# A change to a kernel

A Trainium2 kernel in Tile. Each change is traced through the code before it is run; then its result is given, and at the end why.

## The inputs

From the reference program:

~~~python
D_MODEL = 1024
BATCH = 1
SEQ = 1024
DEPTH = 2
DEC_BATCH = 8
DEC_SEQ = 8
PAST_LEN = 8192
PAGE_SIZE = 128
N_MIXERS = 2
N_A_LAYERS = (DEPTH + 1) // 2
N_B_LAYERS = DEPTH // 2
D_RNN = D_MODEL
RG_BLOCKS = 16
RG_BW = D_RNN // RG_BLOCKS
CONV_W = 4
RG_C = 8.0
GLA_HEADS = 4
GLA_DK = D_MODEL // 2
GLA_DV = D_MODEL
GLA_HK = GLA_DK // GLA_HEADS
GLA_HV = GLA_DV // GLA_HEADS
GLA_RANK = 16
GLA_TAU = 16.0
GLA_CHUNK = 64
GLA_IN = 2 * GLA_DK + 2 * GLA_DV + GLA_RANK
N_MEM = 256
XA_HEADS = 4
XA_HD = D_MODEL // XA_HEADS
D_FF = 4 * D_MODEL
EPS = 1e-6
kernel_name = "hybrid_rglru_gla_memxattn_step"
~~~

The reference program's inputs, by name, type and shape:

~~~text
x_prompt: float32 [1, 1024, 1024]
x_sample: float32 [8, 8, 1024]
mem_prompt: float32 [1, 256, 1024]
state_rglru_h: float32 [1, 8, 1024]
state_rglru_conv: float32 [1, 8, 3, 1024]
state_gla_S: float32 [1, 8, 4, 128, 256]
cache_mem_k: float32 [2, 8, 256, 4, 256]
cache_mem_v: float32 [2, 8, 256, 4, 256]
norm_mix_g: float32 [2, 1024]
norm_xa_g: float32 [2, 1024]
norm_mem_g: float32 [2, 1024]
norm_mlp_g: float32 [2, 1024]
final_norm_g: float32 [1024]
rg_w_in: float32 [1, 1024, 2048]
rg_conv_w: float32 [1, 4, 1024]
rg_conv_b: float32 [1, 1024]
rg_w_a: float32 [1, 16, 64, 64]
rg_b_a: float32 [1, 1024]
rg_w_x: float32 [1, 16, 64, 64]
rg_b_x: float32 [1, 1024]
rg_lambda: float32 [1, 1024]
rg_w_out: float32 [1, 1024, 1024]
gla_w_in: float32 [1, 1024, 3088]
gla_w_a2: float32 [1, 16, 512]
gla_b_a: float32 [1, 512]
gla_norm_g: float32 [1, 256]
gla_w_out: float32 [1, 1024, 1024]
xa_wq: float32 [2, 1024, 1024]
xa_wk: float32 [2, 1024, 1024]
xa_wv: float32 [2, 1024, 1024]
xa_wo: float32 [2, 1024, 1024]
mlp_w1: float32 [2, 1024, 4096]
mlp_w2: float32 [2, 4096, 1024]
~~~

## The kernel

This version passes the check below. Parts that the changes do not touch are left out, as marked.

~~~python
import types
from contextlib import ExitStack
import concourse.bass as bass
import concourse.tile as tile
from concourse import mybir
from concourse.masks import make_identity
F32 = mybir.dt.float32
R32 = mybir.dt.float32r
U8 = mybir.dt.uint8
AF = mybir.ActivationFunctionType
OP = mybir.AluOpType
AX = mybir.AxisListType
D = 1024
NK = D // 128
EPS = 1e-6
COL = [0, 384, 768]
WID = [384, 384, 320]
PRO = [384, 384, 256]
NC = len(COL)
# ... lines 20 to 22 left out
MAXW = max(WID)
V_MIX, V_XA, V_MEM, V_MLP, V_FIN = 0, 2, 4, 6, 8
# ... lines 25 to 27 left out
def f32(ap):
    return ap.bitcast(F32)
def strided(ap, dims):
    return bass.AP(tensor=ap.tensor, offset=ap.offset, ap=[list(ap.ap[0])] + [list(d) for d in dims])
class Step:
    def __init__(self, tc, a, ctx):
        self.tc, self.nc, self.a, self.ctx = tc, tc.nc, a, ctx
        pool = lambda name, bufs=1, **kw: ctx.enter_context(tc.tile_pool(name=name, bufs=bufs, **kw))
        self.cp = pool("const")
        self.xp = pool("resid")
        self.wp = pool("weights")
        self.hp = pool("hidden")
        self.sp = pool("small")
        self.pp = pool("psum", space=bass.MemoryType.PSUM)
# ... lines 42 to 48 stand in the diff
        self.wide_out = False
        self.normed = [None] * NC
        self.rstd_done = [None] * NC
    def ps(self, tag, bufs):
        return self.pp.tile([128, 512], F32, name=tag, tag=tag, bufs=bufs)
    def pa(self):
        return self.ps("pa", 2)
# ... lines 56 to 59 left out
    def small(self, tag, cols, bufs=4):
        return self.sp.tile([128, cols], F32, name=tag, tag=tag, bufs=bufs)
    def new_phase(self, name, more_raw=0):
# ... lines 63 to 67 left out
        self.ph = self.phase_stack.enter_context(self.tc.tile_pool(name=name, bufs=1))
    def t(self, tag, shape, dtype=F32, bufs=1):
        return self.ph.tile(shape, dtype, name=tag, tag=tag, bufs=bufs)
    def mm3(self, out, lh, ll, rh, rl, first, last):
        mm = self.nc.tensor.matmul
        mm(out, lh, rh, start=first, stop=False)
        mm(out, lh, rl, start=False, stop=False)
        self.last_mm = mm(out, ll, rh, start=False, stop=last)
    def unit_list(self):
        a, u = self.a, []
        def cols(w, c0):
            for half in range(2):
                u.append(("in", w[half * 512:half * 512 + 512, c0:c0 + 256].rearrange("(k p) m -> p k m", p=128)))
        def pair(w, c0, c1):
            for half in range(2):
                r = slice(half * 512, half * 512 + 512)
                u.append(("two", (w[r, c0:c0 + 128].rearrange("(k p) m -> p k m", p=128),
                                  w[r, c1:c1 + 128].rearrange("(k p) m -> p k m", p=128))))
        def rows(w, r0):
            for i in range(2):
                u.append(("out", w[r0 + i * 128:r0 + i * 128 + 128, :]))
# ... lines 89 to 112 left out
    def pump(self, loads=None, also=None):
        nc = self.nc
        while True:
            moved = False
            n = self.n_load
            own = "raw" not in self.raw_at.values()
            more = n < self.phase_end and list(self.raw_at.values()).count("more") < self.more_raw
            if n < len(self.units) and (own or more) and (loads is None or n < loads):
                self.raw_at[n] = "raw" if own else "more"
                if own:
                    raw = self.wp.tile([128, 1024], F32, name="raw", tag="raw", bufs=1)
                else:
                    raw = self.t("raw", [128, 1024], F32, self.more_raw)
                kind, src = self.units[n]
                if kind == "in":
                    v = raw.rearrange("p (k m) -> p k m", k=4)
                    step = 2 if loads is not None else 4
                    for k in range(0, 4, step):
                        nc.sync.dma_start(v[:, k:k + step, :], src[:, k:k + step, :])
                        if loads is not None:
                            also.pop(0)()
                elif kind == "two":
                    v = raw.rearrange("p (k m) -> p k m", k=4)
                    nc.sync.dma_start(v[:, :, :128], src[0])
                    nc.sync.dma_start(v[:, :, 128:], src[1])
                else:
                    nc.sync.dma_start(raw, src)
                self.raws[n] = raw
# ... lines 141 to 143 left out
            if n < self.n_load and loads is None and (n < self.RING or n - self.RING in self.freed):
                raw = self.raws.pop(n)
                del self.raw_at[n]
                hi = self.wp.tile([128, 1024], R32, name="whi", tag="whi", bufs=self.RING)
                lo = self.wp.tile([128, 1024], R32, name="wlo", tag="wlo", bufs=self.RING)
                cols = 512 if n < 2 else 1024
                for i in range(0, 1024, cols):
                    o = slice(i, i + cols)
                    nc.scalar.copy(hi[:, o], raw[:, o])
                    nc.vector.tensor_sub(lo[:, o], raw[:, o], f32(hi[:, o]))
# ... lines 154 to 158 left out
    def get(self):
        out = []
        self.pump()
        for _ in range(2):
            n = self.n_get
            assert n in self.ready, (n, self.n_split, self.n_load)
            hi, lo = self.ready.pop(n)
            out.append((n, hi, lo))
            self.n_get += 1
        return out
    def free(self, us):
# ... lines 170 to 202 stand in the diff
                    k = half * 4 + kk
                    self.mm3(p[m][:, :w], hv[:, kk, ms], lv[:, kk, ms], self.xh[c][:, k, :], self.xl[c][:, k, :],
                             k == 0, k == 7)
        return p
    def gemm_tok(self, us, c, t0, tw, out):
        for half, (_, hi, lo) in enumerate(us):
            hv, lv = (t.rearrange("p (k m) -> p k m", k=4) for t in (hi, lo))
            for kk in range(4):
                k = half * 4 + kk
                xs = slice(t0, t0 + tw)
                mm = self.nc.tensor.matmul
                mm(out, self.xh[c][:, k, xs], hv[:, kk, :], start=k == 0, stop=False)
                mm(out, self.xh[c][:, k, xs], lv[:, kk, :], start=False, stop=False)
                mm(out, self.xl[c][:, k, xs], hv[:, kk, :], start=False, stop=k == 7)
    def gemm_out(self, us, hT, c, norm=None, last=False):
        nc, w = self.nc, WID[c]
# ... lines 219 to 224 stand in the diff
                o = p[:, (m - m0) * w:(m - m0 + 1) * w]
                for i, (_, hi, lo) in enumerate(us):
                    self.mm3(o, hi[:, ms], lo[:, ms], hh[:, i, :w], hl[:, i, :w], i == 0, i == 1)
            x = self.x[c][:, m0:m0 + per, :]
            nc.vector.tensor_add(x, x, p[:, :per * w].rearrange("p (m t) -> p m t", m=per))
            if norm is not None:
                for m in range(m0, m0 + per):
                    self.norm_tile(c, m, norm)
                    if norm == V_FIN and c:
                        self.between[c, m]()
        if last:
# ... lines 236 to 238 left out
    def queue_out(self, us, hT, c, norm):
        self.pend.append(lambda: self.gemm_out(us, hT, c, norm, c == NC - 1))
    def hidden(self):
        hh = self.hp.tile([128, 2, MAXW], R32, name="hh", tag="hh", bufs=2)
        hl = self.hp.tile([128, 2, MAXW], R32, name="hl", tag="hl", bufs=2)
        return hh, hl
    def norm_tile(self, c, m, norm):
        nc, w = self.nc, WID[c]
        x = self.x[c][:, m, :]
        if m == 0:
            self.acc[c] = self.sp.tile([128, MAXW], F32, name="acc", tag="acc", bufs=2)
            nc.scalar.activation(self.acc[c][:, :w], x, AF.Square)
        else:
            sq = self.sp.tile([128, MAXW], F32, name="sq", tag="sq", bufs=2)
            nc.scalar.activation(sq[:, :w], x, AF.Square)
            self.last_acc = (nc.vector if m % 4 == 3 and (c, norm) != (1, V_FIN) else nc.gpsimd).tensor_add(self.acc[c][:, :w], self.acc[c][:, :w], sq[:, :w])
        g = self.vec[:, m, norm:norm + 1]
        if norm == V_FIN:
            if self.on_pool(c, m):
                nc.scalar.activation(x, x, AF.Copy, scale=g)
        else:
            nc.scalar.activation(self.xh[c][:, m, :], x, AF.Copy, scale=g)
            nc.vector.scalar_tensor_tensor(self.xl[c][:, m, :], x, g, f32(self.xh[c][:, m, :]),
                                           op0=OP.mult, op1=OP.subtract)
# ... lines 263 to 271 stand in the diff
    def inv_rms(self, out, ms, rows, cols):
        nc = self.nc
        t = self.small("irms", 4)
        r, cs = out[:rows], slice(0, cols)
        nc.scalar.activation(t[:rows, cs], ms, AF.Ln, bias=self.eps[:rows, :])
        nc.scalar.activation(r, t[:rows, cs], AF.Exp, scale=-0.5)
        u = self.small("irms2", 4)
        nc.vector.scalar_tensor_tensor(u[:rows, cs], ms, EPS, r, op0=OP.add, op1=OP.mult)
        nc.vector.tensor_mul(u[:rows, cs], u[:rows, cs], r)
        nc.vector.tensor_scalar(u[:rows, cs], u[:rows, cs], -0.5, 1.5, op0=OP.mult, op1=OP.add)
        nc.vector.tensor_mul(r, r, u[:rows, cs])
    def rstd_sum(self, c, norm):
        nc, w = self.nc, WID[c]
        acc, r = self.acc[c][:, :w], self.rstd[c]
# ... lines 286 to 292 stand in the diff
            nc.scalar.copy(ah, acc)
            nc.vector.tensor_sub(al, acc, f32(ah))
            self.in_order(nc.tensor.matmul(p, self.ones_r, ah, start=True, stop=False))
            nc.tensor.matmul(p, self.ones_r, al, start=False, stop=True)
        nc.scalar.activation(r, p, AF.Ln, bias=self.eps)
        nc.scalar.activation(r, r, AF.Exp, scale=-0.5)
        u = self.sp.tile([128, MAXW], F32, name="nu", tag="acc", bufs=2)[:, :w]
        nc.vector.scalar_tensor_tensor(u, p, EPS, r, op0=OP.add, op1=OP.mult)
# ... lines 301 to 307 stand in the diff
            self.finish(c)
    def rstd_col(self, c, norm):
        nc = self.nc
        p = self.pm()
        for i, (j, t0, tw) in enumerate(TILES[c]):
            nc.tensor.matmul(p[:tw, i:i + 1], self.rstd[c][:, t0:t0 + tw], self.ident[:, 0:1], start=True, stop=True)
        j0, n = TILES[c][0][0], len(PTILES[c])
        nc.vector.tensor_copy(self.rtok[:, j0:j0 + n], p[:, 0:n])
        if c == NC - 1:
            nc.vector.tensor_copy(self.rtok[:64, 8:9], p[:64, n:n + 1])
        self.rstd_done[c] = norm
    def in_order(self, mm):
        if self.last_mm is not None:
            self.tc.add_manual_dep(mm.ins, self.last_mm.ins.name, mybir.DependencyInfo(
                mybir.DependencyClass.NoSync, mybir.DependencyReason.DATA), reason="order")
    def tok_sum(self, c):
        nc = self.nc
        p = self.pm()
        for i, (j, t0, tw) in enumerate(TILES[c]):
            mm = nc.tensor.matmul(p[:tw, i:i + 1], self.acc[c][:, t0:t0 + tw], self.ones, start=True, stop=True)
            if i == 0:
                self.in_order(mm)
        j0, n = TILES[c][0][0], len(PTILES[c])
        self.inv_rms(self.rtok[:, j0:j0 + n], p[:, 0:n], 128, n)
    def tok_row(self, c):
        nc, w = self.nc, WID[c]
        p = self.pm()
        for i, (j, t0, tw) in enumerate(TILES[c]):
            mm = nc.tensor.transpose(p[:, t0:t0 + tw], self.rtok[:tw, j:j + 1].to_broadcast([tw, 128]), self.ident[:tw, :tw])
            if i == 0:
                self.in_order(mm)
        nc.scalar.copy(self.rstd[c], p[:, :w])
    def on_pool(self, c, m):
        return c < 2 and m % (4, 2)[c] == 0
    def piece(self, c, m):
        nc, w = self.nc, WID[c]
        x = self.x[c][:, m, :]
        if self.on_pool(c, m):
            nc.gpsimd.tensor_mul(x, x, self.rstd[c])
        else:
            mul = nc.vector.scalar_tensor_tensor(x, x, self.vec[:, m, V_FIN:V_FIN + 1], self.rstd[c], op0=OP.mult, op1=OP.mult)
            if c == 1:
                self.tc.add_manual_dep(mul.ins, self.last_acc.ins.name, mybir.DependencyInfo(
                    mybir.DependencyClass.NoSync, mybir.DependencyReason.DATA), reason="order")
        if m % 2:
            nc.sync.dma_start(self.a.yT[:, m - 1:m + 1, COL[c]:COL[c] + w], self.x[c][:, m - 1:m + 1, :])
    def last_pieces(self):
        do = lambda m: lambda: self.piece(0, m)
        no = lambda: None
        first = [no, lambda: self.tok_row(0), no, do(0), do(1), do(2), do(4), do(3)]
        then = [do(5), no, do(6), no, lambda: self.tok_sum(1), do(7), lambda: self.tok_row(1), no]
        self.between = {(c, m): fn for c, fns in ((1, first), (2, then)) for m, fn in enumerate(fns)}
# ... lines 360 to 365 stand in the diff
            self.tc.add_manual_dep(load.ins, ins.ins.name, mybir.DependencyInfo(
                mybir.DependencyClass.NoSync, mybir.DependencyReason.DATA), reason="table")
    def consts(self):
        nc, a, cp = self.nc, self.a, self.cp
        self.ident = cp.tile([128, 128], F32, name="ident")
        make_identity(nc, self.ident)
        self.ones_r = cp.tile([128, 128], R32, name="ones_r")
# ... lines 373 to 377 left out
        self.rtok = cp.tile([128, 9], F32, name="rtok")
        self.vec = cp.tile([128, NK, V_N], F32, name="vec")
        nc.sync.dma_start(self.vec, a.vec)
        self.table()
        self.x = [self.xp.tile([128, NK, WID[c]], F32, name=f"x{c}") for c in range(NC)]
        self.xh = [self.xp.tile([128, NK, WID[c]], R32, name=f"xh{c}") for c in range(NC)]
        self.xl = [self.xp.tile([128, NK, WID[c]], R32, name=f"xl{c}") for c in range(NC)]
        self.rstd = [self.xp.tile([128, WID[c]], F32, name=f"rstd{c}") for c in range(NC)]
        self.acc = [None] * NC
    def mem_kv(self):
        nc, a = self.nc, self.a
        self.new_phase("kv", 2)
        memT = self.t("memT", [128, NK, 256])
        piece = lambda k: lambda: nc.sync.dma_start(memT[:, k:k + 2, :], a.memT[:, k:k + 2, :])
        piece(0)()
        self.pump(2, [piece(2), piece(4), piece(6), lambda: None])
        hi = [self.t("mh", [128, NK, 256], R32), self.xh[NC - 1]]
        lo = [self.t("ml", [128, NK, 256], R32), self.xl[NC - 1]]
        def parts(l, k):
            g = self.vec[:, k, V_MEM + l:V_MEM + l + 1]
            h = hi[l][:, k, :256]
            nc.scalar.activation(h, memT[:, k, :], AF.Copy, scale=g)
            nc.vector.scalar_tensor_tensor(lo[l][:, k, :256], memT[:, k, :], g, f32(h), op0=OP.mult, op1=OP.subtract)
        for k in range(NK):
            parts(0, k)
        acc = self.sp.tile([128, MAXW], F32, name="acc", tag="acc", bufs=2)[:, :256]
        nc.scalar.activation(acc, memT[:, 0, :], AF.Square)
        for k in range(1, NK):
            sq = self.sp.tile([128, MAXW], F32, name="sq", tag="sq", bufs=2)[:, :256]
# ... lines 407 to 410 left out
        def mem_rms():
# ... lines 412 to 416 left out
            for mt in range(2):
                nc.tensor.transpose(p[:, mt * 128:mt * 128 + 128], rs[:, mt:mt + 1].to_broadcast([128, 128]), self.ident)
            nc.scalar.copy(rsb, p[:, :256])
        tiles = [(c, m) for c in range(NC) for m in range(NK)]
        def fill(n, cs=NC - 1):
            for _ in range(n):
                if not tiles or tiles[0][0] >= cs:
                    break
                c, m = tiles.pop(0)
# ... lines 426 to 428 left out
                if m == NK - 1:
                    self.norm_end(c, V_MIX)
        n = 0
        for l in range(2):
            for is_v in range(2):
                for h in range(4):
# ... lines 435 to 439 left out
                    for half, (_, wh, wl) in enumerate(us):
                        hv, lv = (t.rearrange("p (k m) -> p k m", k=4) for t in (wh, wl))
                        for m in range(2):
                            sl = slice(m * 128, m * 128 + 128)
                            for kk in range(4):
                                first, last = half == 0 and kk == 0, half == 1 and kk == 3
                                xh, xl = hi[l][:, half * 4 + kk, :256], lo[l][:, half * 4 + kk, :256]
                                o = p[m][:, :256]
                                if is_v:
                                    mm = nc.tensor.matmul
                                    mm(o, xh[:, sl], hv[:, kk, :], start=first, stop=False)
                                    mm(o, xh[:, sl], lv[:, kk, :], start=False, stop=False)
                                    mm(o, xl[:, sl], hv[:, kk, :], start=False, stop=last)
                                else:
                                    self.mm3(o, hv[:, kk, sl], lv[:, kk, sl], xh, xl, first, last)
# ... lines 455 to 457 left out
                    s = self.hp.tile([128, 2, MAXW], F32, name="kvo", tag="hl" if n % 2 else "hh", bufs=2)[:, :, :256]
                    for m in range(2):
                        if is_v:
                            nc.scalar.activation(s[:, m, :], p[m][:, :256], AF.Copy, scale=rs[:, m:m + 1])
                        else:
                            nc.vector.tensor_mul(s[:, m, :], p[m][:, :256], rsb)
                    nc.gpsimd.dma_start((a.mem_v if is_v else a.mem_kT)[l, h].rearrange("(t p) c -> p t c", p=128), s)
# ... lines 465 to 472 stand in the diff
        for m in range(0, NK, 4):
            nc.sync.dma_start(self.x[c][:, m:m + 4, :], a.xT[:, m:m + 4, COL[c]:COL[c] + WID[c]])
    def rg_consts(self):
        nc = self.nc
        lam = self.vec[:, :, V_LAM]
        t = lambda n: self.cp.tile([128, 8], F32, name=n)
# ... lines 479 to 481 left out
        nc.scalar.activation(e, e, AF.Exp, scale=-1.0)
# ... lines 483 to 495 left out
    def rg_gate_w(self, g):
        nc, a = self.nc, self.a
        hi = self.t("gwh", [128, 2, 2, 128], R32)
        lo = self.t("gwl", [128, 2, 2, 128], R32)
        for f in range(2):
            raw = self.sp.tile([128, MAXW], F32, name="gw", tag="sq", bufs=2)
            w = raw[:, :256].rearrange("p (q j) -> p q j", q=2)
            nc.gpsimd.memset(raw[:, :256], 0.0)
# ... lines 504 to 506 left out
            nc.scalar.copy(hi[:, f], w)
            nc.vector.tensor_sub(lo[:, f], w, f32(hi[:, f]))
        return hi, lo
    def rg(self, next_norm):
# ... lines 511 to 513 left out
        self.stage = self.t("stage", [128, NK, 36])
        xc, xcs = {}, {}
        def Y(us, us_o, g, c):
# ... lines 517 to 520 left out
            z = self.t("gy", [128, 2, MAXW], F32, 2)[:, :, :w]
            for f in range(2):
                nc.vector.tensor_mul(z[:, f], p[f][:, :w], self.rstd[c])
# ... lines 524 to 526 left out
            nc.vector.tensor_mul(z, z, xc.pop(c)[:, :, :w])
            hT = self.hidden()
            nc.scalar.copy(hT[0][:, :, :w], z)
            nc.vector.tensor_sub(hT[1][:, :, :w], z, f32(hT[0][:, :, :w]))
            self.queue_out(us_o, hT, c, next_norm if g == 3 else None)
        def X(us, g, c):
            self.need(c, V_MIX)
            p = self.gemm_in(us, c)
            self.need_rstd(c, V_MIX)
# ... lines 536 to 538 left out
            xc[c] = self.t("xc", [128, 2, MAXW], F32, 2)
            todo = []
            for f in range(2):
                ff = 2 * g + f
                s = self.t("xs", [128, 3 + MAXW], F32, 2)
# ... lines 544 to 547 left out
                nc.vector.tensor_mul(s[:, 3:3 + pw], p[f][:, :pw], self.rstd[c][:, :pw])
                nc.gpsimd.tensor_copy(halo[:, f, :], s[:, pw:pw + 3])
                parts = [(lambda j, s=s: s[:, j:j + pw], xc[c][:, f, :pw])]
                if c == NC - 1:
                    sv = s[:, 259:347].rearrange("p (b t) -> p b t", b=8)
                    nc.gpsimd.tensor_copy(sv[:, :, 0:3], self.vec[:, ff, V_CS:V_CS + 24].rearrange("p (b j) -> p b j", b=8))
                    nc.vector.tensor_mul(sv[:, :, 3:11], p[f][:, 256:320].rearrange("p (b t) -> p b t", b=8),
                                         self.rstd[c][:, 256:320].rearrange("p (b t) -> p b t", b=8))
                    parts.append((lambda j, sv=sv: sv[:, :, j:j + 8], xc[c][:, f, 256:320].rearrange("p (b t) -> p b t", b=8)))
                    nc.gpsimd.tensor_copy(self.stage[:, ff, 0:24].rearrange("p (b j) -> p b j", b=8), sv[:, :, 8:11])
                    nc.gpsimd.tensor_copy(self.stage[:, ff, 24:27], s[:, 256:259])
                todo.append((ff, parts))
# ... lines 560 to 566 left out
            ch = self.t("xch", [128, 2, MAXW], R32, 1)
            cl = self.t("xcl", [128, 2, MAXW], R32, 1)
            nc.scalar.copy(ch[:, :, :w], xc[c][:, :, :w])
            nc.vector.tensor_sub(cl[:, :, :w], xc[c][:, :, :w], f32(ch[:, :, :w]))
            xcs[c] = (ch, cl)
        def G(gw, g, c):
            w = WID[c]
            gh, gl = gw
            ch, cl = xcs.pop(c)
            h = xc[c][:, :, :w]
            r, i, e = (self.t(n, [128, 2, MAXW])[:, :, :w] for n in ("rt", "it", "et"))
# ... lines 578 to 583 left out
            for f in range(2):
                sc = slice(2 * g + f, 2 * g + f + 1)
                nc.scalar.activation(e[:, f], r[:, f], AF.Exp, scale=self.m8[:, sc])
                nc.scalar.activation(r[:, f], r[:, f], AF.Tanh, scale=self.p8[:, sc])
            for f in range(2):
                q = self.t("xs", [128, 3 + MAXW], F32, 2)[:, :w]
# ... lines 590 to 605 left out
            else:
                st = self.stage[:, 2 * g:2 * g + 2, :]
                nc.gpsimd.tensor_copy(st[:, :, 35], h[:, :, 255])
                nc.gpsimd.tensor_copy(st[:, :, 27:35], h[:, :, 256:320].rearrange("p f (b t) -> p f b t", b=8)[:, :, :, 7])
        for g in range(4):
            self.pop()
            us_x = self.get()
# ... lines 613 to 636 stand in the diff
        norm = V_MLP + l
        self.new_phase(f"mlp{l}", 1)
        self.wide_out = True
        for g in range(16):
            if g == 15:
                self.wide_out = False
            ua = ub = None
            outs = []
            for c in range(NC):
# ... lines 646 to 651 left out
                    self.free(ua)
                self.need_rstd(c, norm)
                hh, hl = self.hidden()
                r = self.t("r", [128, 2, MAXW], F32, 2)[:, :, :w]
                for f in range(2):
                    nc.vector.scalar_tensor_tensor(r[:, f], p[f][:, :w], 0.0, self.rstd[c], op0=OP.max, op1=OP.mult)
# ... lines 658 to 664 stand in the diff
                self.queue_out(ub, (hh, hl), c, next_norm if g == 15 else None)
    def xattn(self, l, next_norm):
        nc, a = self.nc, self.a
        norm = V_XA + l
        self.new_phase(f"xa{l}")
        qs = self.t("qs", [128, 2, 8, 32])
        nc.gpsimd.memset(qs, 0.0)
        st = {}
        def split(ch, cl, src):
            nc.scalar.copy(ch, src)
            nc.vector.tensor_sub(cl, src, f32(ch))
        def load(src, tag="kvt", bufs=8):
            t = self.t(tag, [128, 2, 256], F32, bufs)
            nc.sync.dma_start(t, src.rearrange("(t p) c -> p t c", p=128))
            return t
        def load_split(src, tag):
            raw = load(src, "kvr", 1)
            hi = self.t(tag + "h", [128, 2, 256], R32)
            lo = self.t(tag + "l", [128, 2, 256], R32)
            split(hi, lo, raw)
            return hi, lo
        def Q(h, c):
# ... lines 687 to 691 left out
            self.need_rstd(c, norm)
            pw = PRO[c]
            q = self.t("q", [128, 2, MAXW])[:, :, :pw]
            for f in range(2):
                nc.vector.scalar_tensor_tensor(q[:, f, :], p[f][:, :pw], 1.0 / 16.0, self.rstd[c][:, :pw],
                                               op0=OP.mult, op1=OP.mult)
                if c == NC - 1:
                    v8 = lambda ap: ap.rearrange("p (b t) -> p b t", b=8)
                    nc.vector.scalar_tensor_tensor(qs[:, f, :, 0:8], v8(p[f][:, 256:320]), 1.0 / 16.0,
                                                   v8(self.rstd[c][:, 256:320]), op0=OP.mult, op1=OP.mult)
            qh = self.t("qh", [128, 2, MAXW], R32)[:, :, :pw]
            ql = self.t("ql", [128, 2, MAXW], R32)[:, :, :pw]
# ... lines 704 to 716 left out
        def scores(h, c):
# ... lines 718 to 721 left out
            for b in range(0, n, 2):
                p = self.pm()
                for t in range(b, min(b + 2, n)):
                    o = p[:, (t - b) * 256:(t - b) * 256 + 256]
                    ts = slice(t * 128, t * 128 + 128)
                    for dt in range(2):
                        mm = nc.tensor.matmul
                        mm(o, qh[:, dt, ts], kh[:, dt, :], start=dt == 0, stop=False)
                        mm(o, qh[:, dt, ts], kl[:, dt, :], start=False, stop=False)
                        mm(o, ql[:, dt, ts], kh[:, dt, :], start=False, stop=dt == 1)
                softmax(p, P[:, b:min(b + 2, n), :])
            st["P", c] = P
        def p_trans(h, c):
            P = st.pop(("P", c))
# ... lines 736 to 743 left out
        def p_v(h, c):
            pw = PRO[c]
            ph_, pl = st.pop("PT")
# ... lines 747 to 773 left out
        def sample_p(h):
            P = self.t("P", [128, 3, 256])[:, 0:2, :]
            softmax(st.pop("s"), P)
            return P
        def sample_v(h, P, vals, hT):
            p = turn(P)
            pt = self.t("pt", [128, 2, 2, 128])
            nc.scalar.copy(pt, p)
            so = self.pb()
            dots(so, lambda o, s, i: pt[:, s, o, i * 32:i * 32 + 32], vals)
            ot = self.t("q", [128, 2, MAXW])[:, :, 0:256]
            nc.vector.tensor_copy(ot, so.rearrange("p (a b) -> p a b", a=2))
            p = turn(ot)
            for s in range(2):
                view = lambda t: t[:, s, 256:320].rearrange("p (o i t) -> p o i t", o=2, i=4)
                split(view(hT[0]), view(hT[1]), p[:, s].rearrange("p o (i c) -> p o i c", i=4)[:, :, :, 0:8])
        items = [(h, c) for h in range(4) for c in range(NC)]
# ... lines 791 to 797 stand in the diff
            if c == 0:
                st["v"] = load_split(a.mem_v[l, h], "v")
                uo = None
            nxt = items[n + 1] if n + 1 < len(items) else None
            tail = c == NC - 1
            if c == NC - 2:
                keys = eight(a.cache_kT, h)
# ... lines 805 to 811 stand in the diff
                vals = eight(a.cache_v, h)
                P = sample_p(h)
            else:
                self.pop()
            hT = p_v(h, c)
            if nxt:
# ... lines 818 to 820 left out
            if tail:
                sample_v(h, P, vals, hT)
                self.pop()
# ... lines 824 to 826 left out
    def gla(self, next_norm):
        nc, a = self.nc, self.a
        norm = V_MIX + 1
# ... lines 830 to 836 left out
        tri = self.t("tt", [128, MAXW], F32, 2)[:, :128]
# ... lines 838 to 840 left out
        blk = self.t("blk", [64, 8])
        nc.gpsimd.affine_select(blk, one[:64, :8], pattern=[[-8, 8]], compare_op=OP.is_ge, fill=0.0, base=0, channel_multiplier=1)
        nc.gpsimd.affine_select(blk, blk, pattern=[[8, 8]], compare_op=OP.is_ge, fill=0.0, base=7, channel_multiplier=-1)
        tri8 = self.t("ki", [128, MAXW])[:64, :64]
        nc.gpsimd.tensor_mul(tri8.rearrange("p (b t) -> p b t", b=8), tri[:64, :64].rearrange("p (b t) -> p b t", b=8),
                             blk[:, :, None].to_broadcast([64, 8, 8]))
        smk = self.t("smk", [64, 64], U8)
        nc.gpsimd.tensor_copy(smk, tri8)
        atts = [self.t(f"att{i}", [128, 128]) for i in range(3)]
        att8 = self.t("att8", [64, 64])
        for t in atts + [att8]:
            nc.gpsimd.memset(t, 0.0)
        qm = self.t("qm", [128, 8, 32])
# ... lines 854 to 862 stand in the diff
        ro = self.t("oro", [128, 9])
        def a_lo(c):
# ... lines 865 to 882 stand in the diff
            gb = self.vec[:, h, V_GB:V_GB + 1]
            t = self.t("tt", [128, MAXW], F32, 2)[:, :w]
            e = [self.t("qi", [128, MAXW]), self.t("ki", [128, MAXW]), self.t("ke", [128, MAXW])]
            m = e[1][:, :w]
            bc = self.t("tt", [128, MAXW], F32, 2)[:, :w]
            nc.scalar.activation(t, p[:, :w], AF.Abs, bias=gb)
            nc.scalar.activation(t, t, AF.Exp, scale=-1.0)
# ... lines 890 to 897 left out
            eg = self.t("eg", [128, 16], F32, 2)
            d = self.t("tt", [128, MAXW], F32, 2)
# ... lines 900 to 902 left out
            nc.scalar.activation(eg[:, 0:n], bv[:, :, 63], AF.Exp, scale=1.0 / 16.0)
            nc.scalar.activation(eg[:, 4:4 + n], bv[:, :, 127], AF.Exp, scale=1.0 / 16.0)
            nc.vector.tensor_sub(view(d), bv, bv[:, :, 63:64].to_broadcast([128, n, 128]))
            nc.scalar.activation(e[0][:, :pw], d[:, :pw], AF.Exp, scale=1.0 / 16.0)
            nc.scalar.activation(e[1][:, :pw], d[:, :pw], AF.Exp, scale=-1.0 / 16.0)
            d = self.t("tt", [128, MAXW], F32, 2)
            nc.vector.tensor_sub(view(d), bv[:, :, 127:128].to_broadcast([128, n, 128]), bv)
            if c == NC - 1:
                sv = bc[:, pw:w].rearrange("p (n t) -> p n t", t=8)
                nc.vector.tensor_sub(d[:, pw:w].rearrange("p (n t) -> p n t", t=8), sv[:, :, 7:8].to_broadcast([128, 8, 8]), sv)
                nc.scalar.activation(eg[:, 8:16], sv[:, :, 7], AF.Exp, scale=1.0 / 16.0)
                nc.scalar.activation(e[0][:, pw:w], bc[:, pw:w], AF.Exp, scale=1.0 / 16.0)
                nc.scalar.activation(e[1][:, pw:w], bc[:, pw:w], AF.Exp, scale=-1.0 / 16.0)
# ... lines 916 to 926 stand in the diff
            w = WID[c]
            p = self.gemm_in(us, c, self.pb)
            if c == NC - 1:
                self.free(us)
            qi, ki, ke, _ = Z[c]
            t = self.t("tt", [128, MAXW], F32, 2)[:, :w]
            nc.vector.scalar_tensor_tensor(t, p[0][:, :w], 128.0 ** -0.5, self.rstd[c], op0=OP.mult, op1=OP.mult)
            nc.vector.tensor_mul(qi[:, :w], qi[:, :w], t)
            t = self.t("tt", [128, MAXW], F32, 2)[:, :w]
            nc.vector.tensor_mul(t, p[1][:, :w], self.rstd[c])
            nc.vector.tensor_mul(ki[:, :w], ki[:, :w], t)
            nc.vector.tensor_mul(ke[:, :w], ke[:, :w], t)
        def core_a(h, c):
            qi, ki, ke, _ = Z[c]
            pk, p = self.pm(), self.pm()
            kT = self.t("kT", [128, MAXW]).rearrange("p (i m) -> p i m", i=3)
            for i, (j, t0, tw) in enumerate(TILES[c]):
                nc.tensor.transpose(pk[:tw, i * 128:i * 128 + 128], ke[:, t0:t0 + tw], self.ident)
            for i, (j, t0, tw) in enumerate(TILES[c]):
                nc.tensor.matmul(p[:tw, i * 128:i * 128 + tw], ki[:, t0:t0 + tw], qi[:, t0:t0 + tw], start=True, stop=True)
            for i, (j, t0, tw) in enumerate(TILES[c]):
                nc.scalar.copy(kT[:tw, i, :], pk[:tw, i * 128:i * 128 + 128])
                nc.vector.copy_predicated(att8 if j == 8 else atts[i], smk if j == 8 else pmask, p[:tw, i * 128:i * 128 + tw])
            pw = PRO[c]
            qh = self.t("qih", [128, MAXW], R32)
            ql = self.t("qil", [128, MAXW], R32)
            nc.scalar.copy(qh[:, :pw], qi[:, :pw])
            nc.vector.tensor_sub(ql[:, :pw], qi[:, :pw], f32(qh[:, :pw]))
            if c == NC - 1:
                nc.gpsimd.tensor_copy(strided(qm[:, 0, 0:1], [[128, 2], [40, 4], [1, 8]]),
                                      qi[:, 256:320].rearrange("p (g b t) -> p g b t", g=2, b=4))
            return kT, qh, ql
        def o_done(j, tw, p):
            nc.vector.tensor_copy(vo[j][:tw, :], p[:tw, :256])
# ... lines 961 to 967 stand in the diff
            for i, (j, t0, tw) in enumerate(PTILES[c]):
                if i % 2 == 0:
                    bank = self.pb()
                kv = bank[:, i % 2 * 256:i % 2 * 256 + 256]
                nc.tensor.matmul(kv, kT[:, i, :], vo[j], start=True, stop=True)
                if (c, i) == (0, 0):
                    S["cur"] = self.t("S", [128, 256])
                    nc.vector.tensor_copy(S["cur"], kv)
                    out.append(None)
                    continue
                st = S["cur"]
                sh, sl = self.t("Sh", [128, 256], R32, 2), self.t("Sl", [128, 256], R32, 2)
                nc.scalar.activation(sh, st, AF.Copy, scale=eg[:, i:i + 1])
                nc.vector.scalar_tensor_tensor(sl, st, eg[:, i:i + 1], f32(sh), op0=OP.mult, op1=OP.subtract)
                nc.vector.scalar_tensor_tensor(st, st, eg[:, 4 + i:5 + i], kv, op0=OP.mult, op1=OP.add)
                out.append((sh, sl))
            return out
        def core_b(h, c, kT, qh, ql, sts):
            eg = Z.pop(c)[3]
            mm = nc.tensor.matmul
            for i, (j, t0, tw) in enumerate(PTILES[c]):
                p = self.pm()
                o, ts = p[:, :256], slice(t0, t0 + 128)
                mm(o, atts[i], vo[j], start=True, stop=sts[i] is None)
                if sts[i] is not None:
                    sh, sl = sts[i]
                    mm(o, qh[:, ts], sh, start=False, stop=False)
                    mm(o, ql[:, ts], sh, start=False, stop=False)
                    mm(o, qh[:, ts], sl, start=False, stop=True)
                o_done(j, tw, p)
            if c == NC - 1:
# ... lines 999 to 1019 stand in the diff
            p = self.gemm_in(us, c)
            if c == NC - 1:
                self.free(us)
            gt = self.t("gt", [128, 2, MAXW])
            for f in range(2):
                nc.vector.tensor_mul(gt[:, f, :w], p[f][:, :w], self.rstd[c])
                sg = self.t("tt", [128, MAXW], F32, 2)[:, :w]
                nc.scalar.activation(sg, gt[:, f, :w], AF.Exp, scale=-1.0)
                nc.scalar.activation(sg, sg, AF.Ln, bias=1.0)
                nc.scalar.activation(sg, sg, AF.Exp, scale=-1.0)
                nc.vector.tensor_mul(gt[:, f, :w], gt[:, f, :w], sg)
            return gt
        def gate(c):
# ... lines 1033 to 1039 left out
            for j, t0, tw in TILES[c]:
                nc.scalar.activation(vo[j][:tw], vo[j][:tw], AF.Copy, scale=ro[:tw, j:j + 1])
        def T(us_o, h, c, gt):
            w = WID[c]
            hT = self.hidden()
            for dt in range(2):
                p = self.pm()
                for j, t0, tw in TILES[c]:
                    nc.tensor.transpose(p[:, t0:t0 + tw], vo[j][:tw, dt * 128:dt * 128 + 128], self.ident[:tw, :tw])
                gn = self.vec[:, dt, V_GN:V_GN + 1]
                z = gt[:, dt, :w]
                nc.vector.scalar_tensor_tensor(z, p[:, :w], gn, z, op0=OP.mult, op1=OP.mult)
                nc.scalar.copy(hT[0][:, dt, :w], z)
                nc.vector.tensor_sub(hT[1][:, dt, :w], z, f32(hT[0][:, dt, :w]))
            self.queue_out(us_o, hT, c, next_norm if h == 3 else None)
        for h in range(4):
            us = self.get()
# ... lines 1057 to 1063 stand in the diff
                    a_lo(c)
# ... lines 1065 to 1081 stand in the diff
                    ug = self.get()
                if c == NC - 1:
                    uo.extend(self.get())
# ... lines 1085 to 1091 stand in the diff
                    self.pop()
            T(uo, h, NC - 1, gt)
    def run(self):
        self.consts()
        self.unit_list()
        self.mem_kv()
        self.rg_consts()
        self.rg(V_XA)
        self.xattn(0, V_MLP)
        self.mlp(0, V_MIX + 1)
        self.gla(V_XA + 1)
        self.xattn(1, V_MLP + 1)
# ... lines 1104 to 1111 stand in the diff
        Step(tc, a, ctx).run()
_OUTS = [('yT', (128, 8, 1088)), ('mem_kT', (2, 4, 256, 256)), ('mem_v', (2, 4, 256, 256)), ('rg_state', (128, 8, 36)),
         ('S_prompt', (1, 1, 4, 128, 256)), ('S_sample', (1, 8, 4, 128, 256))]
_AS_IS = ['state_gla_S', 'rg_w_in', 'rg_w_a', 'rg_w_x', 'rg_w_out', 'gla_w_in', 'gla_w_a2', 'gla_w_out',
          'xa_wq', 'xa_wk', 'xa_wv', 'xa_wo', 'mlp_w1', 'mlp_w2']
def _rows(a):
    import numpy as np
# ... lines 1119 to 1133 left out
def collect(r):
# ... lines 1135 to 1138 left out
    return (c(y[:1024]).reshape(1, 1024, D), c(y[1024:]).reshape(8, 8, D),
# ... lines 1140 to 1142 left out
            c(st[27:35]).reshape(1, 8, D), c(st[0:24]).reshape(1, 8, 3, D), r['S_sample'])
# ... lines 1144 to 1151 left out
def kernel(**inputs):
# ... lines 1153 to 1158 left out
    return collect({name: r.results[0]["out_" + name] for name, _ in _OUTS})
~~~

## The check

Each version is built for the chip and then run in the instruction-level simulator with its race detector on. The run must end, and the outputs must be finite and agree with the reference within bounds. A version can fail by a data race, a semaphore race, a deadlock, NaN or inf, wrong values, a read of memory that it has not written, or a refusal by the build. The simulator fills memory that was never written with NaN and refuses most reads of bytes that still belong to an earlier tile. Tile gives a tile its slot at its first write; tiles of one tag take their slots in the order in which the code first writes them, while other ready work may be reordered; a deadlock over slots is found when the kernel is built.

## Change 1, to the kernel above

~~~diff
--- before.py
+++ after.py
@@ -42,7 +42,7 @@
         self.phase_stack = None
         self.phase_end = 0
         self.pend = []
-        self.defq = []
+        self.mid = []
         self.units = []
         self.n_load = self.n_split = self.n_get = 0
         self.raws, self.raw_at, self.ready, self.freed = {}, {}, {}, set()
@@ -170,33 +170,28 @@
         for n, _, _ in us:
             self.freed.add(n)
         self.pump()
-    def tick(self):
-        due, rest = [], []
-        for n, fn in self.defq:
-            (due if n <= 1 else rest).append((n - 1, fn))
-        self.defq = rest
-        for _, fn in due:
-            fn()
-    def after(self, n, fn):
-        self.defq.append((n, fn))
+    def between_halves(self):
+        if self.mid:
+            self.mid.pop(0)()
     def pop(self):
         if self.pend:
             self.pend.pop(0)()
-            self.tick()
     def need(self, c, norm):
         while self.normed[c] != norm:
             assert self.pend, (c, norm)
             self.pop()
     def need_rstd(self, c, norm):
         while self.rstd_done[c] != norm:
-            assert self.defq, (c, norm)
-            self.tick()
+            assert self.mid, (c, norm)
+            self.between_halves()
     def gemm_in(self, us, c, banks=None):
         w = WID[c]
         banks = banks or self.pa
         p = [banks(), banks()]
         for half, (_, hi, lo) in enumerate(us):
             hv, lv = (t.rearrange("p (k m) -> p k m", k=4) for t in (hi, lo))
+            if half:
+                self.between_halves()
             for m in range(2):
                 ms = slice(m * 128, m * 128 + 128)
                 for kk in range(4):
@@ -219,6 +214,8 @@
         hh, hl = hT
         per = 512 // w
         for n, m0 in enumerate(range(0, NK, per)):
+            if m0 == NK // 2 and norm != V_FIN:
+                self.between_halves()
             p = self.pm() if n % 2 and self.wide_out else self.pb()
             for m in range(m0, m0 + per):
                 ms = slice(m * 128, m * 128 + 128)
@@ -263,9 +260,9 @@
     def norm_end(self, c, norm):
         self.normed[c] = norm
         if norm != V_FIN:
-            self.after(2, lambda: self.rstd_sum(c, norm))
+            self.mid.append(lambda: self.rstd_sum(c, norm))
         elif c == 0:
-            self.after(2, lambda: self.tok_sum(0))
+            self.mid.append(lambda: self.tok_sum(0))
             self.last_pieces()
         elif c == NC - 1:
             self.rstd_sum(c, norm)
@@ -286,7 +283,7 @@
         p = self.pm()[:, :w]
         if norm == V_FIN:
             nc.tensor.matmul(p, f32(self.ones_r), acc, start=True, stop=True)
-            for m in range(NK):
+            for m in range(6):
                 self.piece(1, m)
         else:
             ah, al = (self.sp.tile([128, MAXW], R32, name=n, tag="sq", bufs=2)[:, :w] for n in ("ah", "al"))
@@ -301,7 +298,7 @@
         nc.vector.scalar_tensor_tensor(u, u, -0.5, r, op0=OP.mult, op1=OP.mult)
         nc.vector.scalar_tensor_tensor(r, u, 1.5, r, op0=OP.add, op1=OP.mult)
         if norm == V_MIX + 1:
-            self.after(1, lambda: self.rstd_col(c, norm))
+            self.mid.insert(0, lambda: self.rstd_col(c, norm))
             return
         self.rstd_done[c] = norm
         if norm == V_FIN:
@@ -360,6 +357,8 @@
     def finish(self, c):
         for m in range(NK):
             self.piece(c, m)
+            if m in (2, 3):
+                self.piece(1, m + 4)
     def table(self, ins=None):
         load = self.nc.scalar.preload_act_table_set("natural_log_exp_and_others")
         if ins is not None:
@@ -465,8 +464,8 @@
                     n += 1
                     if l == 0:
                         parts(1, n - 1)
+                    self.between_halves()
                     fill(2)
-                    self.tick()
         fill(NK, NC)
     def load_x(self, c):
         nc, a = self.nc, self.a
@@ -613,24 +612,20 @@
             us_o = []
             X(us_x, g, 0)
             gw = self.rg_gate_w(g)
-            self.tick()
             self.pop()
             X(us_x, g, 1)
-            self.tick()
             self.pop()
             G(gw, g, 0)
             us_y = self.get()
             Y(us_y, us_o, g, 0)
-            self.tick()
             X(us_x, g, 2)
-            self.tick()
             G(gw, g, 1)
             Y(us_y, us_o, g, 1)
-            self.tick()
             us_o.extend(self.get())
             G(gw, g, 2)
+            if g == 3:
+                self.pop()
             Y(us_y, us_o, g, 2)
-            self.tick()
         nc.gpsimd.dma_start(a.rg_state, self.stage)
     def mlp(self, l, next_norm):
         nc = self.nc
@@ -658,7 +653,6 @@
                 nc.scalar.activation(r, r, AF.Square)
                 nc.scalar.copy(hh[:, :, :w], r)
                 nc.vector.tensor_sub(hl[:, :, :w], r, f32(hh[:, :, :w]))
-                self.tick()
                 self.pop()
                 if c == 0:
                     ub = self.get()
@@ -791,7 +785,6 @@
         st["k"] = load_split(a.mem_kT[l, 0], "k")
         self.need(0, norm)
         Q(0, 0)
-        self.tick()
         self.pop()
         scores(0, 0)
         for n, (h, c) in enumerate(items):
@@ -805,7 +798,6 @@
             if nxt:
                 self.need(nxt[1], norm)
                 Q(*nxt)
-                self.tick()
             p_trans(h, c)
             if tail:
                 sample_s(h, keys)
@@ -854,9 +846,11 @@
         nc.gpsimd.memset(qm, 0.0)
         awr = self.t("tt", [128, MAXW], F32, 2)[:, :128].rearrange("p (k m) -> p k m", k=NK)
         nc.sync.dma_start(awr, w_in[:, 3072:3088].rearrange("(k p) m -> p k m", p=128))
-        awp = self.t("kT", [128, MAXW], R32)[:, :256].rearrange("p (k m) -> p k m", k=NK)
-        nc.scalar.copy(awp[:, :, 0:16], awr)
-        nc.vector.tensor_sub(awp[:, :, 16:32], awr, f32(awp[:, :, 0:16]))
+        awp = self.t("gt", [128, 2, MAXW], R32).rearrange("p f t -> p (f t)").rearrange("p (k m) -> p k m", k=NK)
+        av = awp.rearrange("p k (r m) -> p k r m", r=3)
+        wide = awr[:, :, None, :].to_broadcast([128, NK, 3, 16])
+        nc.scalar.copy(av[:, :, :, 0:16], wide)
+        nc.vector.tensor_sub(av[:, :, :, 16:32], wide, f32(av[:, :, :, 0:16]))
         vo = [self.t(f"vo{j}", [128, 256]) for j in range(9)]
         aT, Z, S, s0s = {}, {}, {}, {}
         ss = self.t("oss", [128, 9])
@@ -865,18 +859,24 @@
             w = WID[c]
             p = self.pm()
             for k in range(NK):
-                nc.tensor.matmul(p[:32, :w], awp[:, k, :], self.xh[c][:, k, :], start=k == 0, stop=False)
-                nc.tensor.matmul(p[:32, :w], awp[:, k, :], self.xl[c][:, k, :], start=False, stop=k == NK - 1)
+                nc.tensor.matmul(p[:96, :w], awp[:, k, :], self.xh[c][:, k, :], start=k == 0, stop=False)
+                nc.tensor.matmul(p[:96, :w], awp[:, k, :], self.xl[c][:, k, :], start=False, stop=k == NK - 1)
             self.need_rstd(c, norm)
             tag = "sq" if c < 2 else "acc"
-            aT[c] = self.sp.tile([128, MAXW], F32, name="aT", tag=tag, bufs=2)[:32, :w]
-            nc.vector.tensor_mul(aT[c], p[:32, :w], self.rstd[c][:32, :])
+            aT[c] = self.sp.tile([128, MAXW], R32, name="aT", tag=tag, bufs=2)[:96, :w]
+            t = self.t("tt", [128, MAXW], F32, 2)[:96, :w]
+            nc.vector.tensor_mul(t, p[:96, :w], self.rstd[c][:96, :])
+            nc.scalar.copy(aT[c], t)
+            nc.vector.tensor_sub(aT[c][32:64, :], t[32:64, :], f32(aT[c][32:64, :]))
         def z_chain(h, c):
             w = WID[c]
             if c == 0:
-                Z["w"] = wa2 = self.t("wa2", [32, 128], F32, 1)
-                for i in range(2):
-                    nc.sync.dma_start(wa2[i * 16:i * 16 + 16, :], a.gla_w_a2[0, :, h * 128:h * 128 + 128])
+                raw = self.t("wa2r", [96, 128])
+                for i in range(6):
+                    nc.sync.dma_start(raw[i * 16:i * 16 + 16, :], a.gla_w_a2[0, :, h * 128:h * 128 + 128])
+                Z["w"] = wa2 = self.t("wa2", [96, 128], R32)
+                nc.scalar.copy(wa2, raw)
+                nc.vector.tensor_sub(wa2[64:96, :], raw[64:96, :], f32(wa2[64:96, :]))
             wa2 = Z["w"]
             p = self.pm()
             nc.tensor.matmul(p[:, :w], wa2, aT[c], start=True, stop=True)
@@ -916,11 +916,18 @@
             nc.scalar.activation(e[2][:, :w], d[:, :w], AF.Exp, scale=1.0 / 16.0)
             Z[c] = (*e, eg)
         def V(us, h, c):
+            def out(j, tw, p):
+                self.need_rstd(c, norm)
+                nc.scalar.activation(vo[j][:tw, :], p[:tw, :256], AF.Copy, scale=self.rtok[:tw, j:j + 1])
+            last = None
             for j, t0, tw in TILES[c]:
                 p = self.pa()
                 self.gemm_tok(us, c, t0, tw, p[:tw, :256])
-                self.need_rstd(c, norm)
-                nc.scalar.activation(vo[j][:tw, :], p[:tw, :256], AF.Copy, scale=self.rtok[:tw, j:j + 1])
+                self.between_halves()
+                if last:
+                    out(*last)
+                last = j, tw, p
+            out(*last)
             if c == NC - 1:
                 self.free(us)
         def QK(us, h, c):
@@ -961,7 +968,7 @@
             nc.scalar.activation(p[:tw, :256], p[:tw, :256], AF.Square, accum_out=ss[:tw, j:j + 1])
         def load_s0(h, b):
             s0 = self.t("s0", [128, 2, 256], F32, 4)
-            nc.sync.dma_start(s0, a.state_gla_S[0, b:b + 2, h].rearrange("b k v -> k b v"))
+            nc.sync.dma_start(s0, a.state_gla_S[0, :, h].rearrange("(g b) k v -> b k g v", g=2)[b])
             s0s[b] = s0
         def states(c, kT):
             eg, out = Z[c][3], []
@@ -999,21 +1006,21 @@
                 nc.gpsimd.dma_start(a.S_prompt[0, 0, h], S.pop("cur"))
                 po = self.pm()
                 mm(po[:64, :256], att8, vo[8][:64, :], start=True, stop=False)
-                for b in range(8):
-                    g = b // 4 * 32
-                    mm(po[g:g + 32, :256], qm[:, b, :], s0s[b // 2 * 2][:, b % 2, :], start=False, stop=b % 4 == 3)
-                for b in range(0, 8, 2):
+                for b in range(4):
+                    for i in range(2):
+                        mm(po[i * 32:i * 32 + 32, :256], qm[:, b + 4 * i, :], s0s[b][:, i, :], start=False, stop=b == 3)
+                for b in range(4):
                     s0 = s0s.pop(b)
                     km = self.t("km", [64, 2, 128], F32, 2)
                     nc.vector.tensor_mul(km, kT[:64, 2:3, :].to_broadcast([64, 2, 128]),
-                                         blk[:, b:b + 2, None].to_broadcast([64, 2, 128]))
+                                         blk[:, b::4, None].to_broadcast([64, 2, 128]))
                     p = self.pb()
                     for i in range(2):
                         mm(p[:, i * 256:i * 256 + 256], km[:, i, :], vo[8][:64, :], start=True, stop=True)
                     for i in range(2):
-                        nc.vector.scalar_tensor_tensor(s0[:, i, :], s0[:, i, :], eg[:, 8 + b + i:9 + b + i],
+                        nc.vector.scalar_tensor_tensor(s0[:, i, :], s0[:, i, :], eg[:, 8 + b + 4 * i:9 + b + 4 * i],
                                                        p[:, i * 256:i * 256 + 256], op0=OP.mult, op1=OP.add)
-                    nc.gpsimd.dma_start(a.S_sample[0, b:b + 2, h].rearrange("b k v -> k b v"), s0)
+                    nc.gpsimd.dma_start(a.S_sample[0, :, h].rearrange("(g b) k v -> b k g v", g=2)[b], s0)
                 o_done(8, 64, po)
         def G(us, h, c):
             w = WID[c]
@@ -1057,7 +1064,6 @@
             for c in range(NC):
                 self.need(c, norm)
                 V(us, h, c)
-                self.tick()
                 self.pop()
             if h == 0:
                 for c in range(NC):
@@ -1065,17 +1071,15 @@
             z_chain(h, 0)
             us = self.get()
             QK(us, h, 0)
-            self.tick()
             ug, uo, gt = None, [], None
             for c in range(NC):
                 if c == NC - 1:
-                    for b in range(0, 8, 2):
+                    for b in range(4):
                         load_s0(h, b)
                 core = core_a(h, c)
                 if c + 1 < NC:
                     z_chain(h, c + 1)
                     QK(us, h, c + 1)
-                    self.tick()
                 if c:
                     T(uo, h, c - 1, gt)
                 if ug is None:
@@ -1085,7 +1089,6 @@
                     self.pop()
                 sts = states(c, core[0])
                 gt = G(ug, h, c)
-                self.tick()
                 core_b(h, c, *core, sts)
                 gate(c)
                 if c == NC - 1:
@@ -1104,8 +1107,8 @@
         self.mlp(1, V_FIN)
         while self.pend:
             self.pop()
-        while self.defq:
-            self.tick()
+        while self.mid:
+            self.between_halves()
         self.phase_stack.close()
 def hybrid_step(tc, a):
     with ExitStack() as ctx:
~~~

### Trace

1. Hunks in order.
- `defq` becomes `mid`. `tick`/`after` become `between_halves`, called at `half == 1` of `gemm_in`, at `m0 == 4` of `gemm_out` when norm is not V_FIN, in `need_rstd`, in `mem_kv` before `fill(2)`, and after each `gemm_tok`. Touches tags "acc" and "sq" (2 slots each), `rstd`, `rtok`, pm banks.
- `rstd_col` goes to the front of `mid`.
- V_FIN: pieces (1,6) and (1,7) move into `finish`.
- `rg`: an extra pop at g == 3.
- `gla`: `awp` moves to tag "gt" with 96 columns. `aT` has 96 rows of R32, `wa2` is [96,128] R32, and `wa2r` is a new tag.
- `V`: the copy-out is delayed by one tile.
- `s0`: batches pair as (b, b+4).

2. Can `need_rstd` meet its assertion? `norm_end` appends `rstd_sum`. For V_MIX+1 that call inserts `rstd_col` at index 0 and returns, so the loop runs the column next. Each chain ends in a write of `rstd_done[c]`, and `need` runs first. The loop ends.

3. Can "acc" run out? Slots are held by acc[c] from `norm_tile(c,0)` until `rstd_sum(c)` reads it into `al`. `nu` is first written after that read, so it can take the freed slot. `norm_tile(2,0)` needs acc[0] released. Between the end of out(0) and the start of out(2) lies out(1), whose m0 = 4 step pops `rstd_sum(0)` if no `gemm_in` took it. In mlp(0), g = 15:
- the c=1 pop runs out(0), `mid=[sum0]`;
- gemm_in(c=2) runs sum0, `mid=[col0]`;
- out(1) runs col0 at its middle, then `mid=[sum1]`;
- `V(us,0,0)` runs sum1 after its first tile and col1 after its second;
- the pop then runs out(2).
At most two acc tiles live. No cycle.

4. V_FIN has no middle call. mlp(1), g = 15: the c=1 pop runs out(0), giving `mid=[tok_sum(0)]` and setting `between`. gemm_in(c=2) half 1 runs `tok_sum(0)`, which writes `rtok` and releases acc[0]. The c=2 pop runs out(1), where `tok_row(0)` at m=1 reads `rtok`. out(2) then takes an acc slot; `tok_sum(1)` at m=4 frees acc[1] before `nu`. The producer precedes the reader each time.

5. Is `rstd[c]` overwritten early? Its rewrite follows `norm_end(c)`, which follows `queue_out` with a norm for that chunk. In rg that comes after `Y(3,c)`, in mlp after the `r` product, in gla after `G(ug,3,c)` and `T`. For chunk c all readers are already traced, and Tile orders the WAR. `rtok` is next written at V_FIN, long after `V`.

6. Middle calls within an open accumulation: `gemm_in` holds two pa (or pb) banks with groups open, and `rstd_sum` and `rstd_col` write a pm bank. By the Trainium skill's PSUM page `first_mm` clears only the bank it writes, so the open partial sums keep their bits. In `gemm_out` the call comes before `p` is taken. `in_order` points at `last_mm`, already traced, so no backward edge arises. "sq" tiles in `norm_tile` die at the add, so `ah` and `al` get slots.

7. rg extra pop at g = 3: it follows `us_o.extend(self.get())`, so `gemm_out(us_o, ...)` has both units. It runs out(0), or whatever is oldest. `Y(...,2)` later needs `rstd[2]` and `xh[2]`, untouched. Another pop would take out(1), whose units are also there.

8. `aT` holds the two "sq" slots (c = 0, 1) until z_chain(3,0) and z_chain(3,1), and one "acc" slot (c = 2) until z_chain(3,2). A pending `rstd_sum` in that span would deadlock. Is `mid` empty? `V(us,0,2)` ends with `out(*last)`, whose `need_rstd(2, norm)` ends only once sum2 and col2 have run, and it precedes the `a_lo` loop. The next norm is queued by `T(uo,3,0)` at c = 1, after `z_chain(3,2)`. So no request for "sq" falls in the span.

9. `awp`: 2·384 = 768 = 8·96 columns; `av` is 8×3×32, both halves written by `[128,8,3,16]` operands, three free dimensions each. The skill's scalar-operand page gives the tensor-tensor layout as three 3-D patterns, with partitions counted separately, so the shape fits. Columns 0:16 hold high, 16:32 the remainder, three times. All 96 columns are written before `a_lo`. The "gt" slot is requested again only in `G`, after the last `a_lo`.

10. Split arithmetic. `t` = p·rstd over 96 rows. `aT` rows 0–31 and 64–95 hold rounded t, rows 32–63 the remainder. `wa2` rows 0–63 hold rounded weights, rows 64–95 the remainder. The K = 96 sum is ah·wh + al·wh + ah·wl. Six DMAs of 16 rows fill 0..95 of `raw`. Inputs of each subtraction start on the same partition (32, then 64), so the mixed-quadrant hazard does not arise. In-place reads and writes are at equal addresses. Both matmul operands are written as R32. M = 96 covers whole quadrants. Growth is 512 bytes per partition for `wa2r`.

11. `V` with two pa banks: p0, p1, out(p0), then p2 takes p0's bank; the last is closed by `out(*last)` before `free(us)` and before `states`. Chunk 2 has three tiles, j = 6, 7, 8, all copied.

12. `s0`: "(g b)" with g=2, indexed by b, yields batches b and b+4. `qm` offset 128g+40b+t lies in slot 4g+b at column 8b+t, matching `qm[:, b + 4 * i, :]` into rows 32i. `stop` falls at b = 3 in both row groups, and `att8` started all 64 rows. `blk[:, b::4, None]` picks columns b, b+4; `eg[8+b+4i]` and the store use the same pairing. Four tiles fit `bufs=4`. A stepped slice must be accepted by the indexing; numpy-like indexing suggests it is.

13. Final pieces: chunk 1 gets 0..5 from `rstd_sum`, then 6 and 7 from `finish(2)` at m = 2 and 3. Piece 7 is odd and stores columns 6:8, after piece 6. `finish` runs for c = 2 alone, so each piece runs once.

14. Forecast: no fault found. The riskiest new access is `aT` in the "sq" slots against a later deferred `rstd_sum`; `need_rstd` in `out(*last)` of `V(us,0,2)` closes it. Residual doubt rests on the stepped slice, the 3-free-dimension broadcast and left-out lines.

Verdict before the run: it passes the check (chance of passing: 83 in 100).

### Result

The version passed the check. It also gave the right result on a Trainium2 chip.

## Why change 1 passed

A near version deadlocked:

~~~text
DeadlockException: Deadlock detected!
Tile acc_1352 (needed by I-1353, InstActivation from kernel.py::247) is waiting for a slot of tag 'acc' (without tag= or offset=, a tile's tag is its name) of pool 'small' (bufs=2); all of that tag's slots are held by acc_270, acc_583.
Tile sq_1366 (needed by I-1367, InstActivation from kernel.py::250) is waiting for a slot of tag 'sq' (without tag= or offset=, a tile's tag is its name) of pool 'small' (bufs=2); all of that tag's slots are held by sq_1356, sq_1361.
[cut]
~~~

From that version to this one:

~~~diff
--- before.py
+++ after.py
@@ -465,4 +465,5 @@
                     if l == 0:
                         parts(1, n - 1)
+                    self.between_halves()
                     fill(2)
         fill(NK, NC)
~~~

The place most easily broken is `mem_kv`. It takes x through `norm_tile` by `fill`, but its printed matmuls never go through `gemm_in` or `gemm_out`, so neither of their middle calls empties `mid` there. Tag "acc" has `bufs=2`. Each finished chunk leaves `self.mid.append(lambda: self.rstd_sum(c, norm))`, and acc[c] stays held until that lambda reads it.

The added `self.between_halves()` before `fill(2)` runs once in each of the 2·2·4 = 16 turns. Two tiles a turn end chunk 0 at the fourth fill and chunk 1 at the eighth, going by the printed lines. The calls of turns 5 and 9 then run `rstd_sum(0)` and `rstd_sum(1)`. `fill(NK, NC)` opens chunk 2 after the loop, with both slots free.

The near version lacks only that call. Both sums stay queued, and the first write of the third chunk's tile, acc_1352, waits on acc_270 and acc_583, likely acc[0] and acc[1]. The stalled adds keep sq_1356 and sq_1361, so sq_1366 waits too. The deciding rule is in the message: a tile waits for a slot of its tag, and all were held. The code supplies the order: the releasing reads are traced only after the write that needs a slot, and they first write `ah` and `al` of tag "sq", which come behind sq_1366 in the order of first writes. No program was built from the near version.

The trace in hindsight. The forecast was right. Step 3 asked the deciding question about tag "acc" but ran it only through mlp and gla; it never counted `mem_kv`, where the near version deadlocked. Step 1 listed the call there and no later step tested it. Step 14 therefore named the `aT` slots as the riskiest place and missed this one. Step 9 rested partly on a guess, since the Trainium skill's page on DVE scalar operands names three 3-D patterns without saying that partitions are counted apart. The pass settles that the build accepts `blk[:, b::4, None]` and the broadcast operand, and the separate chip run gave the right result.

To carry over. When work that releases a tile is deferred to calls inside helper routines, check each phase that fills the queue without using those helpers. Count the tag's live tiles there up to the next first write.
